# Transformer block with two attention branches, MLP and seven-product matmuls

A Trainium2 kernel in Tile, and a series of changes to it. Each change is traced through the code, then its result is given.

The kernel normalises the rows, projects them, runs attention A and attention B with relative-position bias, and finishes with the MLP and a last norm. The large products of `pair` and `Down` are formed from seven block products, and a block product takes three float32r matmuls per operand pair, over a high and a low part of each operand. Long work is cut into Python generators: `pair` issues the products and calls `beside()` at fixed places, and `tick` then advances `attention_b` by one yield, while `next(hooks, None)` advances `line` or `entering`. TensorE fills PSUM banks of the tags "mm" (3), "sc" (2), "pt" (2) and "pv" (1), ScalarE and VectorE empty them, and DMAs move tiles to and from DRAM scratch. Tile places the semaphores from the data dependencies, and a tile waits at its first write for a slot of its tag.

## The inputs

The reference program's inputs, by name, type and shape:

~~~text
x_prompt: float32 [1, 256, 1024]
x_sample: float32 [1, 1024, 1024]
rel_bias: float32 [32, 20]
g_mix: float32 [1, 1024]
w_in: float32 [1, 1024, 5120]
b_gate: float32 [1, 2048]
w_branch_a: float32 [1, 512, 1024]
w_branch_b: float32 [1, 256, 1024]
w_out: float32 [1, 1024, 1024]
attn_sink: float32 [1, 8]
g_mlp: float32 [1, 1024]
w_up: float32 [1, 1024, 4096]
w_down: float32 [1, 4096, 1024]
g_final: float32 [1024]
~~~

## The kernel

This version passes the check below. Parts that the changes do not touch are left out, as marked.

~~~python
from contextlib import ExitStack
import numpy as np
import concourse.bass as bass
import concourse.tile as tile
from concourse import mybir
from concourse._compat import with_exitstack
from concourse.masks import make_identity
F32 = mybir.dt.float32
F32R = mybir.dt.float32r
AF = mybir.ActivationFunctionType
ALU = mybir.AluOpType
P = 128
D = 1024
KC = D // P
NS, NP = 1024, 256
T = NS + NP
NT = T // P
BLOCKS = ((0, 512), (512, 512), (1024, 256))
HD = 64
AH = 8
BH = 4
FF = 4 * D
EPS = 1e-6
NEG = -1e30
BUCKETS, MAXD = 32, 1024
ROW = 2 * HD + 4
OFF_Q, OFF_K, OFF_V, OFF_G = 768, 1536, 2304, 3072
N_M, N_Q, N_W, N_Z = 33, 8, 10, 3
AHEAD = 1
TH = T // 2
A11, A12, S2, S3, S1, A22, S4 = range(7)
LINES = ((1, 128, 1, 0, AH, 512, 255), (1, 64, 1, AH, BH, 384, 191), (4, 64, 1, AH + BH, BH, 384, 191),
         (2, 128, 2, AH + BH, BH, 256, 127), (8, 128, 2, AH + 2 * BH, BH, 256, 127),
         (2, 512, 8, AH + 2 * BH, BH, 256, 127))
PAIRS = [(off + 256 * g, off + 256 * g + P) for g in (2, 1, 0) for off in (OFF_K, OFF_Q)]
PAIRS += [(0, P), (2 * P, 3 * P), (512, OFF_G)] + [(OFF_G + P * c, OFF_G + P * c + P) for c in (1, 3, 5, 7, 9)]
PLAIN = range(11, 16)
HALVES = (slice(0, HD), slice(HD, P))
ALL = {mybir.EngineType.Activation, mybir.EngineType.DVE, mybir.EngineType.PE, mybir.EngineType.Pool,
       mybir.EngineType.SP}
STEPS = ((1, 1), (4, 2), (8, 2))
# ... lines 42 to 77 left out
):
    nc = tc.nc
    PSUM = bass.MemoryType.PSUM
    def x_rows(t):
        return x_sample[0, P * t : P * (t + 1), :] if t < 8 else x_prompt[0, P * (t - 8) : P * (t - 7), :]
    def y_rows(t):
        return y_sample[0, P * t : P * (t + 1), :] if t < 8 else y_prompt[0, P * (t - 8) : P * (t - 7), :]
    w_in3 = w_in[0].rearrange("(k p) n -> p k n", p=P)
# ... lines 86 to 90 left out
    const = ctx.enter_context(tc.tile_pool(name="const", bufs=1))
    dram = ctx.enter_context(tc.tile_pool(name="dram", bufs=1, space=bass.MemoryType.DRAM))
    small = ctx.enter_context(tc.tile_pool(name="small", bufs=4))
    slots = ctx.enter_context(tc.tile_pool(name="slots", bufs=N_M))
    psum = ctx.enter_context(tc.tile_pool(name="psum", bufs=1, space=PSUM))
    narrow, narrows = ExitStack(), []
    def slot(name, shape=(P, D), dt=F32):
        return slots.tile(list(shape), dt, name=name, tag="m", bufs=N_M)
    def wslot(name, shape=(P, D), dt=F32):
        return slots.tile(list(shape), dt, name=name, tag="w", bufs=N_W)
    def qslot(name, shape, dt=F32):
        return narrows[0].tile(list(shape), dt, name=name, tag="q", bufs=N_Q)
    def bank(tag, name=None):
        return psum.tile([P, 512], F32, name=name or tag, tag=tag, bufs={"mm": 3, "sc": 2, "pt": 2, "pv": 1}[tag])
# ... lines 105 to 123 left out
        def block(self, b):
            name, k, dt, make = self.spec
            n = BLOCKS[b][1]
            per = min(k, (self.most if b == 2 else 4096) // 4 // n)
            for i in range(k // per):
                self.t[b, i] = make(f"{name}_{b}_{i}", (P, per, n), dt)
        def at(self, k, t0, n, nk=1):
            b = min(t0 // 512, 2)
            per = self.t[b, 0].shape[1]
            o = t0 - BLOCKS[b][0]
            a = self.t[b, k // per][:, k % per : k % per + nk, o : o + n]
            return a[:, 0, :] if nk == 1 else a
# ... lines 136 to 140 left out
    def mm3(ps, pairs):
        seq = [x for (lh, ll), (rh, rl) in pairs for x in ((ll, rh), (lh, rl), (lh, rh))]
        for i, (a, b) in enumerate(seq):
            nc.tensor.matmul(ps, a, b, start=i == 0, stop=i == len(seq) - 1)
            if i % 8 == 7:
                yield
    def run(gen):
        for _ in gen:
            pass
# ... lines 150 to 164 left out
    def fetch():
        src, shape, _ = specs[len(raws)]
        raws.append(wslot("raw", shape))
        nc.sync.dma_start(raws[-1], src)
# ... lines 169 to 189 left out
    ident = const.tile([P, P], F32, name="ident")
    make_identity(nc, ident)
    eps = const.tile([P, 1], F32, name="eps")
    nc.vector.memset(eps, EPS)
    bg = const.tile([P, 2 * KC], F32, name="bg")
    nsink = const.tile([P, AH], F32, name="nsink")
    tab = const.tile([P, P], F32, name="tab")
    nc.gpsimd.memset(tab, 0.0)
    nm_a = const.tile([P, AH, NT], F32, name="nm_a")
    l_a = const.tile([P, AH, NT], F32, name="l_a")
    flip = [0]
    def copy(out, in_, scale=None):
        flip[0] ^= 1
        if flip[0]:
            nc.scalar.activation(out, in_, AF.Copy, scale=1.0 if scale is None else scale)
        elif scale is None:
            nc.vector.tensor_copy(out, in_)
        else:
            nc.vector.tensor_scalar(out, in_, scale, None, op0=ALU.mult)
    NH = AH + 3 * BH
    scr_b = [dram.tile([T, 2, ROW], F32, name=f"scr_b{g}_") for g in range(3)]
    scr_o = [dram.tile([P, AH * HD], F32, name=f"scr_o{t}") for t in range(NT)]
    scr_x = [dram.tile([P, D], F32, name=f"scr_x{t}") for t in range(NT)]
    scr_u = [dram.tile([P, 7, 4, TH], F32, name=f"scr_u{g}") for g in range(FF // P // 8)]
    lines = {}
    def toeplitz(i, cols, first, lo):
        a = lines[i][:, :, :]
        n, length, zero = LINES[i][4:]
        return bass.AP(a.tensor, a.offset + length * lo + zero + first, [[n * length - 1, P], [length, 2], [1, cols]])
    def line(i, make):
        h0, n, length, _ = LINES[i][3:]
        first = sum(x[5] for x in LINES[:i])
        hs = make("z")[:, :length]
        nc.gpsimd.memset(hs, 0.0)
        nc.gpsimd.dma_start(hs[: BUCKETS + 1, :], hot[:, first : first + length])
        yield
        yield
        ps = bank("pv", "line")
        nc.tensor.matmul(ps[:, :length], tab, hs, start=True, stop=True)
        ln = make("z")[:NH, :length]
        nc.vector.tensor_copy(ln, ps[:NH, :length])
        d = dram.tile([n, length], F32, name=f"line{i}")
        nc.gpsimd.dma_start(d, ln[h0 : h0 + n, :])
        wide = dram.tile([P, n, length], F32, name=f"wide{i}")
        nc.gpsimd.dma_start(wide, d[:, :].unsqueeze(0).to_broadcast([P, n, length]))
        lines[i] = wide
        yield
# ... lines 237 to 243 left out
    def halves(which, raw):
        for i in range(2):
            act[which][i] = slot("chi", (P, 2, 512), F32R), slot("clo", (P, 2, 512), F32R)
            yield from split_steps(*act[which][i], raw[i])
    def steps_of(gen, n):
        for _ in range(n):
            next(gen, None)
    def left(which, k):
        hi, lo = act[which][k // 2]
        return hi[:, k % 2, :], lo[:, k % 2, :]
    def turned(t, tags=("pt", "pt")):
        banks = []
        for h in range(2):
            ps = bank(tags[h], "tr")
            for i in range(4):
                k = 4 * h + i
                nc.tensor.transpose(ps[:, P * i : P * (i + 1)], xn[t][:, P * k : P * (k + 1)], ident)
            banks.append(ps.rearrange("p (i q) -> p i q", i=4))
        del xn[t]
        return banks
    def six(ps, lefts, rights, first, last, mid=None):
        seq = [x for (lh, ll), (rh, rl) in zip(lefts, rights) for x in ((rl, lh), (rh, ll), (rh, lh))]
        for i, (a, b) in enumerate(seq):
            nc.tensor.matmul(ps, a, b, start=first and i == 0, stop=last and i == len(seq) - 1,
                             skip_group_check=True)
            if mid and i == len(seq) // 2 - 1:
                mid()
    def each(part, sub):
        hi, lo = part
        if sub is None:
            return [(hi[:, k, :], lo[:, k, :]) for k in range(KC)]
        if len(hi.shape) == 4:
            return [(hi[:, sub, k, :], lo[:, sub, k, :]) for k in range(4)]
        return [(hi[:, 4 * sub + k, :], lo[:, 4 * sub + k, :]) for k in range(4)]
    def seven(ps, which, right, sub, first=True, last=True, mid=None):
        six(ps, [left(which, k) for k in range(4)], each(right, sub), first, last, mid)
    def prompt(part, tag="pv", mid=None):
        ps = bank(tag)
        lefts = [(hp[k // 4][0][:, k % 4, :], hp[k // 4][1][:, k % 4, :]) for k in range(KC)]
        six(ps[:, :NP], lefts, each(part, None), True, True, mid)
        return ps
    def right_pair(cols, out, make=wslot, halt=False):
        eng = nc.vector if halt else nc.gpsimd
        raw = [make("raw", (P, KC, P)) for _ in range(2)]
# ... lines 288 to 305 left out
    scr_v = dram.tile([T, 512 + P + 256], F32, name="scr_v")
    scr_qa = [dram.tile([2, 2, HD, T], F32, name=f"scr_qa{c}") for c in range(4)]
    scr_ka = dram.tile([2, 2, HD, T], F32, name="scr_ka")
    scr_qb = [[dram.tile([P, T], F32, name=f"scr_qb{g}{i}") for i in range(2)] for g in range(3)]
    scr_kb = [[dram.tile([P, T], F32, name=f"scr_kb{g}{i}") for i in range(2)] for g in range(3)]
    scr_g = [dram.tile([P, T], F32, name=f"scr_g{c}") for c in range(2 * KC)]
    scr_h = [dram.tile([P, 2, 2, 512], F32, name=f"scr_h{i}") for i in range(2)]
    shared = {}
    def load_unit(u):
# ... lines 315 to 336 left out
        return st
    def load_prompt(u, st):
        for h in range(2):
            st["q"][h].p = qslot("qp", (P, NP), F32R)
# ... lines 341 to 380 left out
    BATCHES = batches()
    def attention_b(make):
        steps = [BATCHES[j : j + 2] for j in range(0, len(BATCHES), 2)]
        n = len(steps)
        held, rows, live, bias = {}, {}, {}, {}
        def load(j):
            if j >= n:
                return
            qk = held[j] = make("qk", (P, 2, 4 * P))
            for b, (g, i, tiles) in enumerate(steps[j]):
                o = 0
                for t, (pieces, W, _) in tiles:
                    for a, (p0, m, qa, ka) in enumerate(pieces):
                        nc.sync.dma_start(qk[:, b, o + p0 : o + p0 + m], scr_qb[g][i][:, qa : qa + m])
                        k = o + P + P * a
                        nc.sync.dma_start(qk[:, b, k : k + W], scr_kb[g][i][:, ka : ka + W])
                    o += 2 * P
                    if t == 0 or (g, t) == (1, 8):
                        bias[j, b] = load_bias_b(g, i, t, make)
        def load_v(j):
            if not 0 <= j < n:
                return
            v = rows[j] = make("v", (P, 2, 2, P))
            for b, (g, i, tiles) in enumerate(steps[j]):
                o = 0
                for t, (pieces, W, _) in tiles:
                    for _, _, _, ka in pieces:
                        for k in range(W // P):
                            nc.sync.dma_start(v[:, b, o, :], values_rows(g, i, ka // P + k))
                            o += 1
        def scores(j):
            qk = held.pop(j)
            s = make("s", (P, 2, 2, 2 * P))
            st = small.tile([P, 4, 4], F32, name="st", tag="st", bufs=4)
            parts = []
            banks = [bank("sc") for _ in range(2)]
            for b, (g, i, tiles) in enumerate(steps[j]):
                whole, *flat = bias[max(x for x in bias if x <= (j, b))]
                for x, (t, (pieces, W, c0)) in enumerate(tiles):
                    jobs = []
                    bt = whole[:, :, c0 : c0 + W] if c0 is not None else flat[pieces[0][2] >= NS]
                    c = P * (2 * b + x)
                    for h in range(2):
                        ps, d = banks[h], HALVES[h]
                        for a, (p0, nq, _, _) in enumerate(pieces):
                            q, k = 2 * P * x + p0, 2 * P * x + P + P * a
                            nc.tensor.matmul(ps[p0 : p0 + nq, c : c + W], qk[d, b, q : q + nq],
                                             qk[d, b, k : k + W], start=True, stop=True)
                        jobs.append((s[:, b, h, P * x : P * x + W], ps[:, c : c + W], bt[:, h, :], 2 * b + x, h))
                    parts.append(jobs)
            live[j] = s, st
            return [(st, jobs) for jobs in parts]
        def maxima(st, jobs):
            m = small.tile([P, 2], F32, name="m", tag="m")
            for d, src, bt, x, h in jobs:
                nc.vector.tensor_tensor_reduce(d, src, bt, 1.0, -3.0e38, op0=ALU.add, op1=ALU.max,
                                               accum_out=m[:, h : h + 1])
            nc.vector.tensor_scalar(st[:, x, :2], m, -1.0, None, op0=ALU.mult)
        def exponentials(st, jobs):
            for d, _, _, x, h in jobs:
                nc.scalar.activation(d, d, AF.Exp, bias=st[:, x, h : h + 1], accum_out=st[:, x, 2 + h : 3 + h])
        def transposes(j):
            s, st = live[j]
            out = []
            for b, (_, _, tiles) in enumerate(steps[j]):
                ps = bank("pt")
                a = 2 * sum(W // P for _, (_, W, _) in tiles)
                for k in range(a):
                    nc.tensor.transpose(ps[:, P * k : P * k + P],
                                        s[:, b, k % 2, P * (k // 2) : P * (k // 2) + P], ident)
                out.append((ps, a))
            return out
        def turned_rows(j, banks):
            pt = make("pt", (P, 2, 4, P))
            live[j] = pt, live[j][1]
            for b, (ps, a) in enumerate(banks):
                copy(pt[:, b, :a, :], ps[:, : P * a].rearrange("p (i q) -> p i q", q=P))
                yield
        def values_of(j):
            (pt, st), v = live.pop(j), rows.pop(j)
            pv = bank("pv")
            for b, (g, i, tiles) in enumerate(steps[j]):
                for x, (t, (pieces, W, _)) in enumerate(tiles):
                    for h in range(2):
                        c = P * (2 * b + x) + HD * h
                        for k in range(W // P):
                            for a, r in enumerate(HALVES):
                                nc.tensor.matmul(pv[r, c : c + HD], pt[:, b, 2 * (x + k) + h, r],
                                                 v[:, b, x + a * (len(pieces) - 1) + k, HALVES[h]],
                                                 start=k == 0, stop=k == W // P - 1)
            return pv, st
        def leave(j, pv, st):
            o = make("o", (P, 4, ROW), n=2)
            for b, (g, i, tiles) in enumerate(steps[j]):
                c, nt = 2 * b, len(tiles)
                if b == 0 or nt != len(steps[j][0][2]) or nt == 1:
                    m = 4 if b == 0 and nt == len(steps[j][1][2]) == 2 else nt
                    nc.scalar.activation(o[:, c : c + m, : 2 * HD],
                                         pv[:, P * c : P * (c + m)].rearrange("p (x c) -> p x c", c=P), AF.Copy)
                    nc.gpsimd.tensor_copy(o[:, c : c + m, 2 * HD :], st[:, c : c + m, :])
                for x, (t, (pieces, _, _)) in enumerate(tiles):
                    for p0, nq, qa, _ in pieces:
                        nc.gpsimd.dma_start(scr_b[g][qa : qa + nq, i, :], o[p0 : p0 + nq, c + x, :])
        load(0)
        yield
        for j in range(n + 2):
            banks = transposes(j - 1) if 0 <= j - 1 < n else None
            out = values_of(j - 2) if 0 <= j - 2 < n else None
            posts = scores(j) if j < n else []
            side = turned_rows(j - 1, banks) if banks else iter(())
            for k in range(8):
                if k == 0 and out:
                    leave(j - 2, *out)
                if k < len(posts):
                    maxima(*posts[k])
                if 0 < k <= len(posts):
                    exponentials(*posts[k - 1])
                if k == 1:
                    load_v(j - 1)
                    load(j + 1)
                if k in (2, 4):
                    next(side, None)
                yield
    def entering():
        nonlocal unit0
        fetch()
        yield
        yield
        unit0 = load_unit(0), load_bias(0, wslot)
        yield
        for i in range(2):
            h21[i] = slot("hhi", (P, 2, 512), F32R), slot("hlo", (P, 2, 512), F32R)
            for j in range(2):
                nc.sync.dma_start(h21[i][j].bitcast(F32), scr_h[i][:, j])
        prepare()
        yield
# ... lines 517 to 522 left out
    def h_at(k, t0, n):
        if t0 >= NS:
            (hi, lo), c, q = hp[k // 4], k % 4, slice(t0 - NS, t0 - NS + n)
        else:
            (hi, lo), c, q = home(t0 // P, k), k % 2, slice(t0 % 512, t0 % 512 + n)
        return hi[:, c, q], lo[:, c, q]
    with ExitStack() as pre:
        late = pre.enter_context(tc.tile_pool(name="values", bufs=1))
        def own(name, shape, dt=F32, n=1):
            return late.tile(list(shape), dt, name=name, tag=name, bufs=n)
        xs, sds = {}, {}
        gm = slot("gm")
        NV = (512, 384)
        v_raw, v_parts = {}, {}
        def load_x(t):
            xs[t] = slot("xt")
            nc.sync.dma_start(xs[t], x_rows(t))
        def load_v(v, i):
            raw = v_raw[v, i] = slot("vraw", (P, 2, NV[v]))
            ks = slice(2 * i, 2 * i + 2)
            if v == 0:
                nc.sync.dma_start(raw, w_in3[:, ks, OFF_V : OFF_V + 512])
            else:
                nc.sync.dma_start(raw[:, :, :P], w_in3[:, ks, 640 : 640 + P])
                nc.sync.dma_start(raw[:, :, P:], w_in3[:, ks, OFF_V + 512 : OFF_V + 768])
        def split_v(v, i):
            if v == 0:
                hi, lo = wslot("vhi", (P, 2, 512), F32R), wslot("vlo", (P, 2, 512), F32R)
            else:
                hi, lo = own("v2", (P, 2, 384), F32R, 8), own("v2", (P, 2, 384), F32R, 8)
            split(hi, lo, v_raw.pop((v, i)))
            v_parts[v, i] = hi, lo
        def square(t):
            xn[t] = slot("xn")
            ss = small.tile([P, 1], F32, name="ss")
            nc.scalar.activation(xn[t], xs[t], AF.Square, accum_out=ss)
            sds[t] = small.tile([P, 1], F32, name="sd")
            nc.scalar.activation(sds[t], ss, AF.Sqrt, bias=eps, scale=1.0 / D)
        def scale(t):
            rs = small.tile([P, 1], F32, name="rs")
            nc.vector.reciprocal(rs, sds.pop(t))
            nc.vector.scalar_tensor_tensor(xn[t], xs.pop(t), rs, gm, op0=ALU.mult, op1=ALU.mult)
        def two(name):
            return [slot(name, (P, 2, 512)) for _ in range(2)]
        def turn(t):
# ... lines 568 to 596 left out
            for i in range(2):
                p0, p1 = (banks[h][:, 2 * i : 2 * i + 2, :] for h in range(2))
                if t < 4:
                    nc.scalar.activation(raw[A11][i][:, :, cols], p0, AF.Copy)
                    nc.scalar.activation(raw[A12][i][:, :, cols], p1, AF.Copy)
                else:
                    nc.vector.tensor_tensor(raw[S3][i][:, :, cols], raw[A11][i][:, :, cols], p0, op=ALU.subtract)
                    nc.vector.tensor_tensor(raw[S1][i][:, :, cols], raw[A11][i][:, :, cols],
                                            raw[S3][i][:, :, cols], op=ALU.subtract)
                    nc.vector.tensor_tensor(raw[S1][i][:, :, cols], raw[S1][i][:, :, cols], p1, op=ALU.add)
        raw = {}
        def values(t, v, ps, ks=range(KC)):
            n = NV[v]
            for k in ks:
                lh, ll = h_at(k, P * t, P)
                rh, rl = (x[:, k % 2, :] for x in v_parts[v, k // 2])
                for j, (a, b) in enumerate(((lh, rh), (lh, rl), (ll, rh))):
                    nc.tensor.matmul(ps[:, :n], a, b, start=k == 0 and j == 0, stop=k == KC - 1 and j == 2)
        def evac(t, v, ps):
            rows = slice(P * t, P * t + P)
# ... lines 617 to 619 left out
            else:
                nc.scalar.activation(vo, ps[:, : NV[v]], AF.Copy)
            nc.gpsimd.dma_start(scr_v[rows, 512 * v : 512 * v + NV[v]], vo)
        load_x(0)
        nc.sync.dma_start(gm, g_mix[0].partition_broadcast(P))
        load_x(1)
        load_v(0, 0)
        load_v(0, 1)
        load_x(2)
        load_v(0, 2)
        load_v(0, 3)
        for t in range(3, 6):
            load_x(t)
# ... lines 633 to 638 left out
        load_x(7)
        load_v(1, 2)
        load_v(1, 3)
        load_x(8)
        load_x(9)
        warm = small.tile([P, 1], F32, name="sd")
        nc.scalar.activation(warm, eps, AF.Sqrt)
        turns = [turn(t) for t in range(NT)]
        square(0)
        scale(0)
        next(turns[0])
        square(1)
        scale(1)
        next(turns[0])
        split_v(0, 0)
        next(turns[1])
        split_v(0, 1)
        next(turns[1])
        square(2)
        split_v(0, 2)
        scale(2)
        next(turns[0], None)
        split_v(0, 3)
        pss = [bank("mm", "v") for _ in range(2)]
        for i in range(4):
            for t in range(2):
                values(t, 0, pss[t], range(2 * i, 2 * i + 2))
            if i == 2:
                next(turns[2])
        next(turns[2])
        square(3)
        next(turns[1], None)
        scale(3)
        square(4)
        next(turns[2], None)
        nc.vector.memset(tab[BUCKETS : BUCKETS + 1, :], NEG)
        nc.vector.tensor_scalar(nsink, nsink, -1.0, None, op0=ALU.mult)
        for t in range(2):
            evac(t, 0, pss[t])
        parts0 = []
        b0 = right_pair([w_in3[:, :, c : c + P] for c in PAIRS[0]], parts0, slot)
# ... lines 680 to 715 left out
    if True:
        both = first_part.enter_context(tc.tile_pool(name="both", bufs=1))
        ticks, stores = [0], []
        def stage(name, shape=(P, 512), dt=F32, n=1):
            n = {"c": 2, "z": N_Z}.get(name, n)
            return both.tile(list(shape), dt, name=name, tag=name, bufs=n)
        def store(dst, src):
            stores.append((ticks[0], dst, src))
        def flush(all_=False):
            while stores and (all_ or stores[0][0] < ticks[0]):
                nc.sync.dma_start(*stores.pop(0)[1:])
# ... lines 727 to 736 left out
            def sum(self, t0, n, ps, other):
                out, a, b = self.views(t0, n, ps, other)
                nc.vector.scalar_tensor_tensor(out, a, self.scale, b, op0=ALU.mult, op1=ALU.add)
            def direct(self, t0, n, ps):
                out, a = self.views(t0, n, ps)
                nc.scalar.activation(out, a, AF.Copy, scale=self.scale)
# ... lines 743 to 750 left out
            def sum(self, t0, n, ps, other):
                nc.vector.scalar_tensor_tensor(other, ps, self.scale, other, op0=ALU.mult, op1=ALU.add)
                split(*self.pieces(t0, n), other)
            def direct(self, t0, n, ps):
                hi, lo = self.pieces(t0, n)
                nc.scalar.activation(hi, ps[:, :n], AF.Copy, scale=self.scale)
                nc.vector.scalar_tensor_tensor(
                    lo, ps[:, :n], self.scale, hi.bitcast(F32), op0=ALU.mult, op1=ALU.subtract)
# ... lines 759 to 762 left out
            def sum(self, t0, n, ps, other):
                z = stage("z")
                nc.vector.tensor_tensor(z, ps, other, op=ALU.add)
                store(scr_g[self.c][:, t0 : t0 + n], z)
            def direct(self, t0, n, ps):
                z = stage("z")[:, :n]
                nc.scalar.activation(z, ps[:, :n], AF.Copy)
                store(scr_g[self.c][:, t0 : t0 + n], z)
# ... lines 771 to 780 left out
        def pair(b, parts, cols, nxt, hooks, beside):
            one, two = (out_of(c) for c in cols)
            x, y = bank("mm", "x"), bank("mm", "y")
            np_ = []
            nb = right_pair([w_in3[:, :, c : c + P] for c in nxt], np_, halt=True) if nxt else iter(())
            seven(x, A11, parts[0], 0, last=False, mid=beside)
            c1 = stage("c")
            nc.scalar.activation(c1, x, AF.Copy, scale=one.scale)
            beside()
            steps_of(b, 2)
            seven(y, A12, parts[0], 1, mid=beside)
            one.sum(0, 512, y, c1)
            beside()
            steps_of(b, 2)
            pa = prompt(parts[0], "mm", beside)
            next(nb, None)
            next(hooks, None)
            one.direct(NS, NP, pa)
            beside()
            seven(x, S2, parts[1], 0, False, False, beside)
            c2 = stage("c")
            nc.scalar.activation(c2, x, AF.Copy, scale=one.scale)
            beside()
            steps_of(b, 2)
            z = bank("mm", "z")
            seven(z, S3, parts[1], 1, last=False, mid=beside)
            c7 = stage("c")
            nc.scalar.activation(c7, z, AF.Copy, scale=two.scale)
            beside()
            next(hooks, None)
            def halfway():
                beside()
                steps_of(nb, 1)
            seven(x, S1, parts[2], 0, False, False, halfway)
            two.sum(512, 512, x, c7)
# ... lines 816 to 819 left out
            one.sum(512, 512, z, c2)
            steps_of(nb, 2)
            beside()
            next(hooks, None)
            seven(x, S4, parts[3], 1, False, mid=beside)
            two.direct(0, 512, x)
            beside()
            two.direct(NS, NP, prompt(parts[3], "mm", beside))
            beside()
            return nb, np_
        def tick():
            ticks[0] += 1
            flush()
            if ticks[0] == 18 * 2 + 1 or ticks[0] > 18 * 2 + 5:
                next(att_b, None)
        b, p = iter(()), parts0
        att_b = attention_b(stage)
        for j in range(len(PAIRS)):
            if j == len(PAIRS) - 1:
                hooks = entering()
            else:
                hooks = line((4, 5, 2, 3, 1, 0)[j], stage) if j < len(LINES) else iter(())
            b, p = pair(b, p, PAIRS[j], PAIRS[j + 1] if j + 1 < len(PAIRS) else None, hooks, tick)
        run(att_b)
        flush(True)
    first_part.close()
    narrows.append(narrow.enter_context(tc.tile_pool(name="narrows", bufs=N_Q)))
    merged = {}
    if True:
        att_pool = ExitStack()
        att = att_pool.enter_context(tc.tile_pool(name="att", bufs=3))
        def a3(name, shape=(P, 2, 3 * P), n=3, dt=F32):
            return att.tile(list(shape), dt, name=name, tag=name, bufs=n)
# ... lines 853 to 858 left out
        def scores(u, t):
# ... lines 860 to 862 left out
            m = small.tile([P, 2], F32, name="m", tag="m")
# ... lines 864 to 879 left out
        def transposes(u, t):
            W = tiles[t][1]
            s = live[u, t]
            pt = a3("pt", (P, 6, P), 2)
            jobs = [(b, h) for b in range(W // P) for h in range(2)]
            banks = []
            for i, (b, h) in enumerate(jobs):
                if i % 4 == 0:
                    banks.append((i, min(len(jobs), i + 4), bank("pt")))
                ps = banks[-1][2]
                nc.tensor.transpose(ps[:, P * (i % 4) : P * (i % 4) + P], s[:, h, P * b : P * b + P], ident)
            for i, e, ps in banks:
                copy(pt[:, i:e, :], ps[:, : P * (e - i)].rearrange("p (i q) -> p i q", q=P))
            live[u, t] = pt
        def values_of(u, t):
            lo, W, _ = tiles[t]
            pt = live.pop((u, t))
            v, rest = units[u][0]["v"]
            pv = bank("pv")
            for h in range(2):
                for b in range(W // P):
                    k = lo + b
                    src = v[:, k, HALVES[u // 2]] if k < 8 else rest[:, k - 8, HALVES[u // 2]]
                    for rows_ in HALVES:
                        nc.tensor.matmul(pv[rows_, HD * h : HD * h + HD], pt[:, 2 * b + h, rows_], src,
                                         start=b == 0, stop=b == W // P - 1)
            o = a3("o", (P, P), 4)
            copy(o, pv[:, :P])
            nc.gpsimd.dma_start(scr_o[t][:, P * u : P * u + P], o)
# ... lines 909 to 941 left out
        def merge(i, t):
            r = rows_b.pop((i, t))
            nm, ls = r[:, :, :, 2 * HD : 2 * HD + 2], r[:, :, :, 2 * HD + 2 :]
            mm = small.tile([P, 2, 2], F32, name="mm_", tag="m")
            nc.vector.tensor_tensor(mm, nm[:, :, 0], nm[:, :, 1], op=ALU.min)
            nc.vector.tensor_tensor(mm, mm, nm[:, :, 2], op=ALU.min)
            e = small.tile([P, 2, 3, 2], F32, name="e", tag="e", bufs=2)
            nc.vector.tensor_tensor(e, mm.unsqueeze(2).to_broadcast([P, 2, 3, 2]), nm, op=ALU.subtract)
            nc.scalar.activation(e, e, AF.Exp)
            z = small.tile([P, 2, 3, 2], F32, name="z", tag="z", bufs=2)
# ... lines 952 to 966 left out
            yield
        def merges_of(seq):
            load_rows(*seq[0])
            for n, x in enumerate(seq):
# ... lines 971 to 1031 left out
        def tick(n):
            while done[0] * 120 < 31 * n and done[0] < 31:
                next(fill, None)
                done[0] += 1
            while done[1] * 96 < 41 * (n - 6):
                next(merges, None)
                done[1] += 1
            if n in (96, 104):
                fetch()
# ... lines 1041 to 1158 left out
    raws_h = {}
    def turn_prompt(t, tags=("pt", "pt")):
        if not hp_raw:
            for i in range(2):
# ... lines 1163 to 1172 left out
    def turn_sample(t):
# ... lines 1174 to 1179 left out
        for h in range(2):
            for i in range(2):
                nc.scalar.activation(raws_h[half, h][i][:, :, cols], banks[h][:, 2 * i : 2 * i + 2, :], AF.Copy)
    def combine():
        a11, a12, a21, a22 = raws_h[0, 0], raws_h[0, 1], raws_h[1, 0], raws_h[1, 1]
        s1 = [slot("s1", (P, 2, 512)) for _ in range(2)]
        s2 = [slot("s2", (P, 2, 512)) for _ in range(2)]
        combined.update({S1: s1, S2: s2, S3: a21, A22: a22, S4: a12})
        for q in (slice(0, 3 * P), slice(3 * P, 4 * P)):
            for i in range(2):
                nc.vector.tensor_tensor(s1[i][:, :, q], a21[i][:, :, q], a22[i][:, :, q], op=ALU.add)
                yield
                nc.vector.tensor_tensor(s2[i][:, :, q], s1[i][:, :, q], a11[i][:, :, q], op=ALU.subtract)
                yield
            for i in range(2):
                nc.vector.tensor_tensor(a21[i][:, :, q], a11[i][:, :, q], a21[i][:, :, q], op=ALU.subtract)
                yield
# ... lines 1197 to 1221 left out
    with ExitStack() as pre:
        late = pre.enter_context(tc.tile_pool(name="late", bufs=4))
        def lslot(name, shape=(P, D), dt=F32):
            return late.tile(list(shape), dt, name=name, tag="l4", bufs=6)
# ... lines 1226 to 1232 left out
        def ahead():
            yield from b0
            yield from halves(A11, raws_h[0, 0])
            yield from halves(A12, raws_h[0, 1])
        more, sums = ahead(), combine()
        for hh in range(2):
            sl = slice(512 * hh, 512 * hh + 512)
            ws = [weight(0) for _ in range(4)]
            for t in range(NT):
# ... lines 1242 to 1261 left out
                ss = small.tile([P, 1], F32, name="ss")
                nc.scalar.activation(xn[t], x2[t], AF.Square, accum_out=ss)
                sd = small.tile([P, 1], F32, name="sd")
# ... lines 1265 to 1268 left out
                rs = small.tile([P, 1], F32, name="rs")
# ... lines 1270 to 1279 left out
    NG = FF // P // 8
    ORDER = (S1, A11, S2, S3, S4, A22, A12)
    C11, C12, C21, C22 = range(4)
    TO = ((C22, C12), (C11,), (C12,), (C21, C22), (C12,), (C21,), (C11,))
    JOBS = [(n, 2 * p + i) for p in range(NG // 2) for n in range(7) for i in range(2)]
    class Down:
# ... lines 1286 to 1288 left out
        def make(self, name, shape=(P, 2, 512), dt=F32):
            return self.late.tile(list(shape), dt, name=name, tag="l4", bufs=8)
        def block(self, g, k, h, make=wslot, queue=None):
            b = self.blocks[g, k, h] = [make("raw", (P, 2, 512)) for _ in range(2)]
            for i in range(2):
                j = 4 * g + 2 * i
                (queue or nc.sync).dma_start(b[i], w_down4[:, j : j + 2, k, 512 * h : 512 * h + 512])
        def loads(self, n, g):
            if n == 1:
                self.block(g, 1, 1, slot)
            elif n == 4:
                self.block(g, 1, 0, slot)
            elif n == 5 and g < NG - 2:
                self.block(g + 2, 0, 0)
                self.block(g + 2, 0, 1)
        def combine(self, n, g):
            at = lambda k, h: self.blocks[g, k, h]
            if n == 0:
                self.t[g] = [slot("t1", (P, 2, 512)) for _ in range(2)]
                jobs = self.t[g], at(0, 1), at(0, 0)
            elif n == 2:
                jobs = self.t[g], at(1, 1), self.t[g]
            elif n == 3:
                jobs = at(0, 1), at(1, 1), at(0, 1)
            elif n == 5:
                jobs = self.t[g], at(1, 0), self.t[g]
            else:
                return
            for o, a, b in zip(*jobs):
                nc.gpsimd.tensor_tensor(o, a, b, op=ALU.subtract)
        def source(self, n, g):
            if n in (0, 2, 5):
                return self.t[g]
            return self.blocks[(g,) + {1: (0, 0), 3: (0, 1), 4: (1, 1), 6: (1, 0)}[n]]
        def right(self, n, g, make):
            out = []
            for src in self.source(n, g):
                hi, lo = make("dhi", (P, 2, 512), F32R), make("dlo", (P, 2, 512), F32R)
                split(hi, lo, src)
                out += [(hi[:, k, :], lo[:, k, :]) for k in range(2)]
            self.rights[n, g] = out
        def fetch(self, n, g):
            i = ORDER[n]
            raw = self.raw[n, g] = [slot("uraw", (P, 2, 512)) for _ in range(2)]
            for k in range(2):
                nc.sync.dma_start(raw[k], scr_u[g][:, i, 2 * k : 2 * k + 2, :512])
            raw.append(slot("uraw", (P, 4, P)))
            nc.sync.dma_start(raw[2], scr_u[g][:, i, :, 512:])
        def left(self, n, g, k):
            raw = self.raw[n, g][k]
            if k < 2:
                hi, lo = slot("uhi", (P, 2, 512), F32R), slot("ulo", (P, 2, 512), F32R)
            else:
                last = slot("up", (P, 2, 4, P), F32R)
                hi, lo = last[:, 0], last[:, 1]
            split(hi, lo, raw)
            self.lefts.setdefault((n, g), []).append((hi, lo))
        def at(self, n, g, t, k):
            if t == 4:
                return tuple(x[:, k, :] for x in self.lefts[n, g][2])
            return tuple(x[:, k % 2, P * t : P * t + P] for x in self.lefts[n, g][k // 2])
        def row(self, c, t):
            return (8 if t == 4 else t) if c < 2 else (9 if t == 4 else t + 4)
        def total(self, c, t):
            key, sub = ((c, t // 2), t % 2) if t < 4 else ((None, c // 2), c % 2)
            if key not in self.sums:
                self.sums[key] = slot("v", (P, 2, 512))
            return self.sums[key][:, sub, :]
# ... lines 1357 to 1360 left out
        def begin(self):
# ... lines 1362 to 1364 left out
            yield
            self.combine(*JOBS[0])
            yield
            yield
            self.block(1, 0, 0)
            self.block(1, 0, 1)
            yield
            self.right(*JOBS[0], slot)
            self.combine(*JOBS[1])
            yield
            self.left(*JOBS[0], 0)
            self.left(*JOBS[0], 1)
            yield
            self.fetch(*JOBS[1])
            yield
            self.left(*JOBS[0], 2)
        def ahead(self, s):
            n, g = JOBS[s]
            one, two = (JOBS[i] if i < len(JOBS) else None for i in (s + 1, s + 2))
            if two:
                self.fetch(*two)
# ... lines 1386 to 1395 left out
            for k in range(3):
                if one:
                    self.left(*one, k)
                yield
        def bank(self, n, t, first):
            if first and n not in (2, 3):
                tag = ("mm", "pt", "sc", "mm", "pt", "sc", "mm", "pv")[self.tags % 8]
                self.tags += 1
                self.banks[t] = bank(tag, "dn")
            return self.banks[t]
        def square(self, c, t):
            junk, row = wslot("junk", (P, 512)), self.row(c, t)
            nc.scalar.activation(junk, self.total(c, t), AF.Square, accum_out=self.sq[:, row, c % 2 : c % 2 + 1])
            if c % 2:
                v = self.total(c, t)
                nc.gpsimd.tensor_tensor(v, v, self.gf[:, 512:], op=ALU.mult)
        def spread(self, c, t):
            row = self.row(c, t)
            sq = self.sq[:, row, :]
            nc.vector.tensor_tensor(sq[:, 0:1], sq[:, 0:1], sq[:, 1:2], op=ALU.add)
            self.rs[row] = small.tile([P, 1], F32, name="sd")
            nc.scalar.activation(self.rs[row], sq[:, 0:1], AF.Sqrt, bias=eps, scale=1.0 / D)
        def scale(self, c, t):
            row = self.row(c, t)
            rs = small.tile([P, 1], F32, name="rs")
            nc.vector.reciprocal(rs, self.rs[row])
            a, b = self.total(c, t), self.total(c + 1, t)
            nc.scalar.activation(b, b, AF.Copy, scale=rs)
            nc.sync.dma_start(y_rows(row)[:, 512:], b)
            nc.vector.scalar_tensor_tensor(a, a, rs, self.gf[:, :512], op0=ALU.mult, op1=ALU.mult)
            nc.sync.dma_start(y_rows(row)[:, :512], a)
        def go(self):
            with tc.tile_pool(name="down", bufs=1) as self.late:
                for s, (n, g) in enumerate(JOBS):
                    if s == len(JOBS) - 14:
                        self.gf = wslot("gf")
                        nc.sync.dma_start(self.gf, g_final.partition_broadcast(P))
                        self.sq = small.tile([P, NT, 2], F32, name="sqs", tag="sqs", bufs=1)
                    final = TO[n][0] if n > 4 and g == NG - 1 else None
                    side = self.ahead(s)
                    for t in range(5):
                        ps = self.bank(n, t, g % 2 == 0)
                        six(ps, self.rights[n, g], [self.at(n, g, t, k) for k in range(4)],
                            g % 2 == 0 and n not in (2, 3), g % 2 == 1 and n not in (1, 2))
                        next(side, None)
                        if g % 2 == 0:
                            continue
                        if final is not None and t > 1:
                            self.scale(final, t - 2)
                        for c in TO[n]:
                            v = self.total(c, t)
                            nc.vector.tensor_tensor(v, v, ps, op=ALU.add)
                        if g == NG - 1 and n in (3, 4):
                            self.square((C22, C12)[n - 3], t)
                        elif final is not None:
                            self.square(final, t)
                            if t:
                                self.spread(final, t - 1)
                    if final is not None:
                        self.spread(final, 4)
                        self.scale(final, 3)
                        self.scale(final, 4)
    with ExitStack() as pre:
        late = pre.enter_context(tc.tile_pool(name="stage", bufs=1))
        def stage(name, n, bufs=1):
            return late.tile([P, n], F32, name=name, tag=name, bufs=bufs)
# ... lines 1462 to 1549 left out
        def entering():
            run(halves(S3, combined[S3]))
            yield
            run(turn_prompt(9))
            combine_last(0)
            yield
            run(halves(S1, combined[S1]))
            yield
            run(halves(A22, combined[A22]))
            yield
            yield
            combine_last(1)
            run(halves(S4, combined[S4]))
            yield
            split_prompt()
            yield
# ... lines 1566 to 1571 left out
_INS = ["x_prompt", "x_sample", "rel_bias", "g_mix", "w_in", "b_gate", "w_branch_a", "w_branch_b", "w_out",
        "attn_sink", "g_mlp", "w_up", "w_down", "g_final"]
_OUTS = [((1, NP, D), "float32"), ((1, NS, D), "float32")]
def kernel(**inputs):
# ... lines 1576 to 1579 left out
    for name, a in [(n, inputs[n]) for n in _INS] + [("hot", _constants())]:
        a = np.ascontiguousarray(a)
        arrays[f"in_{name}_dram"] = a
        args.append(nc.dram_tensor(f"in_{name}_dram", a.shape, mybir.dt.from_np(a.dtype), kind="ExternalInput").ap())
    for i, (shape, dtype) in enumerate(_OUTS):
        dt = mybir.dt.from_np(np.dtype(dtype))
        args.append(nc.dram_tensor(f"out_{i}_dram", shape, dt, kind="ExternalOutput").ap())
# ... lines 1587 to 1591 left out
~~~

## The check

Each version is built for the chip and then run in the instruction-level simulator with its race detector on. The run must end, and the outputs must be finite and agree with the reference within bounds. A version can fail by a data race (a PSUM bank conflict among them), a semaphore race, a deadlock, NaN or inf, wrong values, a read of memory that it has not written, or a refusal by the build. The simulator fills memory that was never written with NaN and refuses most reads of bytes that still belong to an earlier tile. Tile gives a tile its slot at its first write; tiles of one tag take their slots in the order in which the code first writes them, while other ready work may be reordered; a deadlock over slots is found when the kernel is built.

## Change 1, to the kernel above

~~~diff
--- before.py
+++ after.py
@@ -430,13 +430,12 @@
                     parts.append(jobs)
             live[j] = s, st
             return [(st, jobs) for jobs in parts]
-        def maxima(st, jobs):
+        def exponentials(st, jobs):
             m = small.tile([P, 2], F32, name="m", tag="m")
             for d, src, bt, x, h in jobs:
                 nc.vector.tensor_tensor_reduce(d, src, bt, 1.0, -3.0e38, op0=ALU.add, op1=ALU.max,
                                                accum_out=m[:, h : h + 1])
             nc.vector.tensor_scalar(st[:, x, :2], m, -1.0, None, op0=ALU.mult)
-        def exponentials(st, jobs):
             for d, _, _, x, h in jobs:
                 nc.scalar.activation(d, d, AF.Exp, bias=st[:, x, h : h + 1], accum_out=st[:, x, 2 + h : 3 + h])
         def transposes(j):
@@ -475,8 +474,7 @@
                 c, nt = 2 * b, len(tiles)
                 if b == 0 or nt != len(steps[j][0][2]) or nt == 1:
                     m = 4 if b == 0 and nt == len(steps[j][1][2]) == 2 else nt
-                    nc.scalar.activation(o[:, c : c + m, : 2 * HD],
-                                         pv[:, P * c : P * (c + m)].rearrange("p (x c) -> p x c", c=P), AF.Copy)
+                    copy(o[:, c : c + m, : 2 * HD], pv[:, P * c : P * (c + m)].rearrange("p (x c) -> p x c", c=P))
                     nc.gpsimd.tensor_copy(o[:, c : c + m, 2 * HD :], st[:, c : c + m, :])
                 for x, (t, (pieces, _, _)) in enumerate(tiles):
                     for p0, nq, qa, _ in pieces:
@@ -491,14 +489,12 @@
             for k in range(8):
                 if k == 0 and out:
                     leave(j - 2, *out)
-                if k < len(posts):
-                    maxima(*posts[k])
                 if 0 < k <= len(posts):
                     exponentials(*posts[k - 1])
                 if k == 1:
                     load_v(j - 1)
                     load(j + 1)
-                if k in (2, 4):
+                if k in (5, 6):
                     next(side, None)
                 yield
     def entering():
@@ -786,12 +782,12 @@
             seven(x, A11, parts[0], 0, last=False, mid=beside)
             c1 = stage("c")
             nc.scalar.activation(c1, x, AF.Copy, scale=one.scale)
+            steps_of(b, 2)
             beside()
-            steps_of(b, 2)
             seven(y, A12, parts[0], 1, mid=beside)
             one.sum(0, 512, y, c1)
+            steps_of(b, 2)
             beside()
-            steps_of(b, 2)
             pa = prompt(parts[0], "mm", beside)
             next(nb, None)
             next(hooks, None)
@@ -800,8 +796,8 @@
             seven(x, S2, parts[1], 0, False, False, beside)
             c2 = stage("c")
             nc.scalar.activation(c2, x, AF.Copy, scale=one.scale)
+            steps_of(b, 2)
             beside()
-            steps_of(b, 2)
             z = bank("mm", "z")
             seven(z, S3, parts[1], 1, last=False, mid=beside)
             c7 = stage("c")
~~~

The change folds maxima into exponentials, lets copy pick the engine in leave, moves the turned_rows steps to k 5 and 6, and puts three steps_of(b, 2) calls ahead of beside(). Two things are to be checked: whether both halves of pt are copied from their "pt" banks before values_of reads them, and whether every slice of s is reduced and exponentiated before transposes reads it.

`transposes(j - 1)` fills both "pt" banks, one per batch, at the start of iteration j. `turned_rows` yields after each copy, so the `next` at k 5 copies batch 0 and the one at k 6 copies batch 1. `values_of(j - 1)` stands at the start of iteration j + 1, behind both. The banks stay held over six yields, but what runs there uses other tags: `pair` takes "mm" and `line` takes "pv". No yield separates `values_of` from `leave`, so "pv" is free at every yield.

`posts` has one entry per tile, at most four, and `0 < k <= len(posts)` calls `exponentials` at k 1 to 4. Each call reduces its two slices into `s`, negates `m` into `st`, and then runs Exp on the same slices. `transposes(j)` follows in iteration j + 1. The single `s` buffer was last read by `transposes(j - 1)`, ahead of k 1.

Each moved `steps_of(b, 2)` stays between the same two products. In `leave`, either engine that `copy` picks can read PSUM.

Verdict: it passes the check.

Result: the version passed the check.

## Change 2, to the kernel above

~~~diff
--- before.py
+++ after.py
@@ -827,10 +827,12 @@
             two.direct(NS, NP, prompt(parts[3], "mm", beside))
             beside()
             return nb, np_
+        turns_b = [18 * 2 + 1] + [18 * 2 + 7 + 8 * j + x for j in range(len(BATCHES) // 2 + 2) for x in range(3)]
         def tick():
             ticks[0] += 1
             flush()
-            if ticks[0] == 18 * 2 + 1 or ticks[0] > 18 * 2 + 5:
+            if turns_b and ticks[0] >= turns_b[0]:
+                turns_b.pop(0)
                 next(att_b, None)
         b, p = iter(()), parts0
         att_b = attention_b(stage)
~~~

The change advances att_b only at ticks listed in turns_b, three per group of eight, and leaves the eight yields per step of attention_b as they are. Two things are to be checked: whether run(att_b) completes all remaining steps before scr_b is read, and whether the tiles and banks that attention_b holds across the new gaps and behind entering can still be released in order.

With n steps, `attention_b` has 1 + 8(n + 2) yields, and `turns_b` has 1 + 3(n + 2) entries, so at least 5(n + 2) yields remain when the pairs are done. `run(att_b)` loops until the generator ends, and iteration n + 1 contains `leave(n - 1)`, the last writer of `scr_b`. The merging code stands behind `first_part.close()`. Resumption s after the first used to come at tick 42 + s and now comes at 43 + 8(s // 3) + s % 3, never sooner, so each load finds its `lines` entry and its stored rows.

"qk", "v", "s" and "pt" have one stage buffer each. Inside the generator the last read of each precedes its next first write, and gaps leave that order alone. The "pt" banks are held from k 0 to k 4 and the "sc" banks to k 3. `pair` uses "mm", `line` uses "pv", and `leave` empties "pv" in the same resumption in which `values_of` fills it. The printed tiles of `entering` carry the tags "w" and "m" of `slots`, which `attention_b` does not use.

Verdict: it passes the check.

Result: the version passed the check.

## Change 3, on top of change 1

~~~diff
--- before.py
+++ after.py
@@ -224,7 +224,7 @@
         nc.gpsimd.dma_start(hs[: BUCKETS + 1, :], hot[:, first : first + length])
         yield
         yield
-        ps = bank("pv", "line")
+        ps = bank("pt", "line")
         nc.tensor.matmul(ps[:, :length], tab, hs, start=True, stop=True)
         ln = make("z")[:NH, :length]
         nc.vector.tensor_copy(ln, ps[:NH, :length])
@@ -412,12 +412,12 @@
             qk = held.pop(j)
             s = make("s", (P, 2, 2, 2 * P))
             st = small.tile([P, 4, 4], F32, name="st", tag="st", bufs=4)
-            parts = []
+            nc_ = []
             banks = [bank("sc") for _ in range(2)]
             for b, (g, i, tiles) in enumerate(steps[j]):
                 whole, *flat = bias[max(x for x in bias if x <= (j, b))]
+                jobs = []
                 for x, (t, (pieces, W, c0)) in enumerate(tiles):
-                    jobs = []
                     bt = whole[:, :, c0 : c0 + W] if c0 is not None else flat[pieces[0][2] >= NS]
                     c = P * (2 * b + x)
                     for h in range(2):
@@ -427,17 +427,18 @@
                             nc.tensor.matmul(ps[p0 : p0 + nq, c : c + W], qk[d, b, q : q + nq],
                                              qk[d, b, k : k + W], start=True, stop=True)
                         jobs.append((s[:, b, h, P * x : P * x + W], ps[:, c : c + W], bt[:, h, :], 2 * b + x, h))
-                    parts.append(jobs)
+                nc_.append((jobs, len(tiles)))
             live[j] = s, st
-            return [(st, jobs) for jobs in parts]
-        def exponentials(st, jobs):
-            m = small.tile([P, 2], F32, name="m", tag="m")
+            return [exponentials(st, b, *x) for b, x in enumerate(nc_)]
+        def exponentials(st, b, jobs, nt):
+            m = small.tile([P, 2, 2], F32, name="m", tag="m")
             for d, src, bt, x, h in jobs:
                 nc.vector.tensor_tensor_reduce(d, src, bt, 1.0, -3.0e38, op0=ALU.add, op1=ALU.max,
-                                               accum_out=m[:, h : h + 1])
-            nc.vector.tensor_scalar(st[:, x, :2], m, -1.0, None, op0=ALU.mult)
+                                               accum_out=m[:, x - 2 * b, h : h + 1])
+            nc.vector.tensor_scalar(st[:, 2 * b : 2 * b + nt, :2], m[:, :nt, :], -1.0, None, op0=ALU.mult)
             for d, _, _, x, h in jobs:
                 nc.scalar.activation(d, d, AF.Exp, bias=st[:, x, h : h + 1], accum_out=st[:, x, 2 + h : 3 + h])
+            yield
         def transposes(j):
             s, st = live[j]
             out = []
@@ -451,10 +452,9 @@
             return out
         def turned_rows(j, banks):
             pt = make("pt", (P, 2, 4, P))
-            live[j] = pt, live[j][1]
             for b, (ps, a) in enumerate(banks):
                 copy(pt[:, b, :a, :], ps[:, : P * a].rearrange("p (i q) -> p i q", q=P))
-                yield
+            live[j] = pt, live[j][1]
         def values_of(j):
             (pt, st), v = live.pop(j), rows.pop(j)
             pv = bank("pv")
@@ -485,18 +485,19 @@
             banks = transposes(j - 1) if 0 <= j - 1 < n else None
             out = values_of(j - 2) if 0 <= j - 2 < n else None
             posts = scores(j) if j < n else []
-            side = turned_rows(j - 1, banks) if banks else iter(())
-            for k in range(8):
-                if k == 0 and out:
-                    leave(j - 2, *out)
-                if 0 < k <= len(posts):
-                    exponentials(*posts[k - 1])
-                if k == 1:
-                    load_v(j - 1)
-                    load(j + 1)
-                if k in (5, 6):
-                    next(side, None)
-                yield
+            if banks:
+                turned_rows(j - 1, banks)
+            for p in posts[:1]:
+                run(p)
+            yield
+            if out:
+                leave(j - 2, *out)
+            for p in posts[1:]:
+                run(p)
+            yield
+            load_v(j - 1)
+            load(j + 1)
+            yield
     def entering():
         nonlocal unit0
         fetch()
@@ -823,10 +824,12 @@
             two.direct(NS, NP, prompt(parts[3], "mm", beside))
             beside()
             return nb, np_
+        turns_b = [18 * 2 + 1] + [18 * 2 + 7 + 8 * j + x for j in range(len(BATCHES) // 2 + 2) for x in range(3)]
         def tick():
             ticks[0] += 1
             flush()
-            if ticks[0] == 18 * 2 + 1 or ticks[0] > 18 * 2 + 5:
+            if turns_b and ticks[0] >= turns_b[0]:
+                turns_b.pop(0)
                 next(att_b, None)
         b, p = iter(()), parts0
         att_b = attention_b(stage)
~~~

The change moves line to "pt", groups the score jobs by batch, makes exponentials a generator and turned_rows a plain function, and runs attention_b in three yields per step under turns_b. Two things are to be checked: whether exponentials fills every element of m and st that it later reads, and whether pv, held across a yield before leave, is not needed by other code meanwhile.

`jobs` is bound once per batch and collects two entries per tile, with the index `2 * b + x`. In `exponentials`, `x - 2 * b` therefore runs over 0 to nt - 1, and the reduces write every element of `m[:, :nt, :]` before `tensor_scalar` reads it. That instruction fills `st[:, 2 * b : 2 * b + nt, :2]`, and each Exp reads its own bias there and writes column 2 + h. `leave` copies `st` only for tiles that exist: four when both batches have two, otherwise `nt`. `run(p)` exhausts both generators before `transposes(j)` in the next iteration.

`values_of(j - 2)` fills the only "pv" bank in the first part of a step, and `leave` reads it behind one yield. In that gap `pair` works in "mm", its `prompt` calls included, and `line` now uses "pt". `turned_rows` is a plain call that copies both "pt" banks ahead of the first yield, so `line` finds them released in code order. `pt` has one stage buffer, and `values_of(j - 2)` has read the old one just before.

Verdict: it passes the check.

Result: the version passed the check.

## Change 4, on top of change 3

~~~diff
--- before.py
+++ after.py
@@ -416,8 +416,8 @@
             banks = [bank("sc") for _ in range(2)]
             for b, (g, i, tiles) in enumerate(steps[j]):
                 whole, *flat = bias[max(x for x in bias if x <= (j, b))]
-                jobs = []
                 for x, (t, (pieces, W, c0)) in enumerate(tiles):
+                    jobs = []
                     bt = whole[:, :, c0 : c0 + W] if c0 is not None else flat[pieces[0][2] >= NS]
                     c = P * (2 * b + x)
                     for h in range(2):
~~~

The change moves jobs = [] in scores from the loop over batches into the loop over tiles, while nc_.append stays in the outer loop. Two things are to be checked: whether the jobs list passed to exponentials covers every tile of its batch, and whether every element of m[:, :nt, :] and every slice of s that transposes reads has been written.

`jobs = []` now runs for every tile, while `nc_.append((jobs, len(tiles)))` stands behind the tile loop. For a batch of two tiles, the case that `leave` tests with `nt == len(steps[j][1][2]) == 2`, the appended list holds only the two jobs of the second tile. Their index is `2 * b + 1`, and nt is 2.

`exponentials` takes a fresh `m` of (P, 2, 2). The two reduces write `m[:, 1, 0]` and `m[:, 1, 1]`, since `x - 2 * b` is 1, and nothing writes `m[:, 0, :]`. The next instruction, `tensor_scalar`, reads `m[:, :nt, :]`: four values per partition, two of them never written. The simulator refuses that read.

There is a second fault: the slices of `s` for the first tile receive neither the biased scores nor the Exp, and `transposes(j)` would read them. That read stands in iteration j + 1, behind the `tensor_scalar`, so `m` is met first. On a chip the first tile of each such batch would have no softmax, so the values would be wrong there too.

Verdict: it reads memory that it has not written, or goes out of bounds.

Result: the version read memory that it had not written, or went out of bounds.

~~~text
RuntimeError: Attempt to read data for sbuf tensor m_1669 (id: 219) accessed memory that's partially uninitialized
~~~
